# A change to a kernel

A Trainium2 kernel in Tile. Each change is traced through the code before it is run; then its result is given, and at the end why.

## The inputs

From the reference program:

~~~python
D_MODEL = 1024
BATCH = 1
SEQ = 1024
DEPTH = 1
DEC_BATCH = 8
DEC_SEQ = 1
PAST_LEN = 8192
PAGE_SIZE = 128
HEAD_DIM = 64
C_RWKV = 3 * D_MODEL // 8
C_HGRN = 3 * D_MODEL // 8
C_LRU = D_MODEL - C_RWKV - C_HGRN
D_MIX = C_RWKV + C_HGRN + C_LRU
RWKV_HEADS = C_RWKV // HEAD_DIM
HGRN_HEADS = C_HGRN // HEAD_DIM
HGRN_KDIM = 64
HGRN_FDIM = HGRN_HEADS * HGRN_KDIM
HGRN_CHUNK = 64
LRU_BLOCKS = 4
LRU_BLOCK = C_LRU // LRU_BLOCKS
CONV_WIDTH = 4
LRU_C = 8.0
W_LORA = 64
A_LORA = 64
G_LORA = 128
RWKV_COLS = 3 * C_RWKV + W_LORA + A_LORA + G_LORA
HGRN_COLS = 2 * HGRN_FDIM + 2 * C_HGRN
LRU_COLS = 2 * C_LRU
C_IN = RWKV_COLS + HGRN_COLS + LRU_COLS
D_FF = 4 * D_MODEL
NORM_EPS = 1e-6
GN_EPS = 64e-5
kernel_name = 'hybrid_rwkv7_hgrn2_rglru_decode_step'
F32 = jnp.float32
_first_inputs = setup_inputs
_narrow_inputs = setup_inputs
~~~

The reference program's inputs, by name, type and shape:

~~~text
x_prompt: float32 [1, 1024, 1024]
x_sample: float32 [8, 1, 1024]
state_wkv: float32 [1, 8, 6, 64, 64]
state_shift: float32 [1, 8, 1024]
state_hgrn: float32 [1, 8, 6, 64, 64]
state_lru: float32 [1, 8, 256]
state_conv: float32 [1, 8, 3, 256]
norm1_g: float32 [1, 1024]
w_in: float32 [1, 1024, 3456]
mu_shift: float32 [1, 1408]
rwkv_w0: float32 [1, 384]
rwkv_w_up: float32 [1, 64, 384]
rwkv_a0: float32 [1, 384]
rwkv_a_up: float32 [1, 64, 384]
rwkv_g_up: float32 [1, 128, 384]
rwkv_k_k: float32 [1, 384]
rwkv_k_a: float32 [1, 384]
rwkv_r_k: float32 [1, 6, 64]
rwkv_ln_w: float32 [1, 384]
rwkv_ln_b: float32 [1, 384]
hgrn_lb: float32 [1, 384]
hgrn_norm_g: float32 [1, 384]
lru_conv_w: float32 [1, 4, 256]
lru_conv_b: float32 [1, 256]
lru_wa: float32 [1, 4, 64, 64]
lru_ba: float32 [1, 256]
lru_wx: float32 [1, 4, 64, 64]
lru_bx: float32 [1, 256]
lru_lambda: float32 [1, 256]
w_out: float32 [1, 1024, 1024]
norm2_g: float32 [1, 1024]
mlp_w1: float32 [1, 1024, 4096]
mlp_w2: float32 [1, 4096, 1024]
final_g: float32 [1024]
~~~

## The kernel

This version passes the check below. Parts that the changes do not touch are left out, as marked.

~~~python
import math
from contextlib import ExitStack
import concourse.bass as bass
import concourse.tile as tile
from concourse import mybir
from concourse.masks import make_identity
from concourse._compat import with_exitstack
F32 = mybir.dt.float32
F32R = mybir.dt.float32r
I32 = mybir.dt.int32
AF = mybir.ActivationFunctionType
ALU = mybir.AluOpType
AX = mybir.AxisListType
PSUM = bass.MemoryType.PSUM
P = 128
D = 1024
KT = 8
T = 1024
NB = 8
TS = T + NB
TP = TS + NB
CH = ((0, 512), (512, 256), (768, 264))
HT = 512
HW = HT + NB
QT = 256
NQ = QT // 64
C = 64
NCK = HT // C
EPS = 1e-6
GN_EPS = 64e-5
DECAY = 0.5 * math.exp(-0.5)
FF = 4096
FB = 4
RPM, HPM = 6, 8
L_EV, L_OPS, D1, D2, D3, D4, D5, D6, D7, D8, D9, D10, D11, D12, D13, D14, D15, D16, D17, D18, D19, D20, D21, D22, D23, D24, D25, D26, D27, D28, D29, D30, D31, D32, D33, D34, D35, D36, D37, D38, D39, D40, D41, D42, L_N0, L_RB = 1.59, 2.88, 2, 10.6, 3.9, 1.6, 1.6, 1.6, 6.4, 1.6, 0.5, 1.6, 4.5, 2.08, 2.6, 1.6, 1.6, 1.4, 1.4, 3.04, 6, 1.6, 1.5, 3, 1.45, 2, 3, 0.8, 2, 2.6, 4, 4, 4, 1.6, 1.6, 6.31, 1.6, 3.3, 3, 0.99, 9.63, 1.6, 2.2, 1.1, 7.82, 0.54
N_WARM = 10
SOON = tuple(f"in{col}_0" for col in (1152, 1280, 0, 384, 768)) + tuple(f"out{m}_1" for m in range(8)) + ("w1_0", "w1_1")
PRI = [-100, 0, 0, 300, 300, 300, 100, 300]
ORDER = [[(x[0], int(x[1])) for x in half.split()] for half in ("r0 w0 l0 h0 r1 l1 h1 r2 h2", "w0 r0 h0 r1 h1 l0 r2 h2 l1")]
NFB = FF // (FB * P)
COL_R, COL_K, COL_V, COL_WA, COL_G = 0, 384, 768, 1152, 1280
COL_HQ, COL_HF, COL_HI, COL_HG = 1408, 1792, 2176, 2560
COL_LX, COL_LG = 2944, 3200
@with_exitstack
def kernel_body(ctx: ExitStack, tc: tile.TileContext, i, o):
    nc = tc.nc
    V, S, G, PE = nc.vector, nc.scalar, nc.gpsimd, nc.tensor
    act = S.activation
    const = ctx.enter_context(tc.tile_pool(name="const", bufs=1))
    psum = ctx.enter_context(tc.tile_pool(name="psum", bufs=1, space=PSUM))
    wpool = ctx.enter_context(tc.tile_pool(name="wpool", bufs=2))
    PS_BUFS = {"big": 2, "ra": 2, "ch": 1, "o": 1, "h": 2}
    def ps(tag, name):
        return psum.tile([P, 512], F32, tag=tag, name=name, bufs=PS_BUFS[tag])
    now = [0.0]
    done = {}
    def mm(out, lhsT, rhs, start=True, stop=True):
        n, m = rhs.free_size(), lhsT.free_size()
        now[0] += n / 2400 if rhs.dtype == F32R else 0.19 if n < 16 else max(n, m) / (600 if m > 64 else 800)
        PE.matmul(out, lhsT, rhs, start=start, stop=stop)
    def tr(out, in_, idn):
        now[0] += 0.11
        PE.transpose(out, in_, idn)
    def ev(key, delay=1.5):
        done[key] = now[0] + delay
    def weave(streams, filler, to_the_end=False):
        live = [[g, 0.0, None, p] for g, p in zip(streams + [filler], PRI)]
        fill = live[-1]
        def ready(s):
            if s[2] is not None:
                if callable(s[2]):
                    if not s[2]():
                        return None
                    s[1], s[2] = now[0], None
                elif s[2] in done:
                    s[1], s[2] = max(s[1], done[s[2]]), None
                else:
                    return None
            return s[1]
        while live if to_the_end else len(live) > 1:
            r = [(ready(s), q, s) for q, s in enumerate(live)]
            r = [x for x in r if x[0] is not None]
            assert r, [s[2] for s in live]
            c = [x for x in r if x[2] is not fill and x[0] <= now[0]] or [x for x in r if x[2] is fill and x[0] <= now[0]]
            if not c:
                now[0] = min(x[0] for x in r)
                continue
            s = min(c)[2]
            try:
                with tc.high_priority(offset=s[3]):
                    w = next(s[0])
            except StopIteration:
                live.remove(s)
                continue
            if isinstance(w, (int, float)):
                s[1] = now[0] + w
            else:
                s[1], s[2] = now[0], w
    def bc(ap, shape):
        return ap.to_broadcast(shape)
    mhalf = const.tile([P, 32], F32, name="mhalf")
    G.memset(mhalf, -0.5)
    def rpow(ap):
        e = mhalf[0:ap.shape[0], 0:ap.free_size()]
        G.tensor_tensor(ap, ap, e if len(ap.shape) == 2 else e.rearrange("p (a b) -> p a b", b=ap.shape[2]), op=ALU.pow)
    mixp = ctx.enter_context(tc.tile_pool(name="mixp", bufs=1, side="right"))
    mix = [mixp.tile([P, TP], F32, name=f"mix{k}") for k in range(KT)]
    XC = ((0, HT), (HT, HT + 2 * NB))
    vt = const.tile([P, i["vecs"].shape[1]], F32, name="vt")
    nc.scalar.dma_start(vt, i["vecs"])
    def x_cols(k, hf):
        return mix[k][:, XC[hf][0]:XC[hf][0] + XC[hf][1]]
    def x_load(hf, ks=range(KT), place=lambda ins: ins):
        for k in ks:
            place(nc.sync.dma_start(x_cols(k, hf), i["xt"][k * P:(k + 1) * P, XC[hf][0]:XC[hf][0] + XC[hf][1]]))
    ident = const.tile([P, P], F32, name="ident")
    make_identity(nc, ident)
    bones = const.tile([P, P], F32, name="bones")
# ... lines 119 to 122 left out
    cmask = const.tile([P, 9, 64], F32, name="cmask")
    id64, smask, lmask = cmask[:, 0, :], cmask[:, 1:3, :], cmask[:, 3:9, :]
    rmask = const.tile([P, NQ, C], F32, name="rmask")
# ... lines 126 to 128 left out
    ones = const.tile([P, 1], F32, name="ones")
    V.memset(ones, 1.0)
    def lm(l, n):
        return bc(lmask[:, l, None, :].bitcast(I32), [P, n, 64])
    at = {}
    nrow = 0
    for name, n in zip((x for x, _ in VECS), (8, 11, 3, 3, 3, 3, 3, 3, 3, 3, 3, 8, 2, 2, 2, 2, 8)):
        at[name] = nrow
        nrow += n
    def vec(name, k, n=1):
        return vt[:, at[name] + k:at[name] + k + n]
    def derived(name, src, n, m, a):
        t = const.tile([P, n], F32, name=name)
        V.tensor_scalar(t, vec(src, 0, n), m, a, op0=ALU.mult, op1=ALU.add)
        return t
# ... lines 144 to 151 left out
    lb = const.tile([P, 3], F32, name="lb")
    lb2 = const.tile([P, 3], F32, name="lb2")
    fA = const.tile([P, 3], F32, name="fA")
    fB = const.tile([P, 3], F32, name="fB")
# ... lines 156 to 162 left out
    nfA = const.tile([P, 3], F32, name="nfA")
    V.tensor_scalar(nfA, fA, -1.0, None, op0=ALU.mult)
    sp2 = const.tile([P, 2], F32, name="sp2")
    sp_e = const.tile([P, 2], F32, name="sp_e")
    sp_q = const.tile([P, 2], F32, name="sp_q")
    sp_s = const.tile([P, 2], F32, name="sp_s")
# ... lines 169 to 182 left out
    nsp2 = const.tile([P, 2], F32, name="nsp2")
    V.tensor_scalar(nsp2, sp2, -2.0, None, op0=ALU.mult)
    wup, aup = (const.tile([P, 384], F32, name=nm) for nm in ("wup", "aup"))
    G.memset(wup[64:128], 0.0)
    G.memset(aup[0:64], 0.0)
    gup = const.tile([P, 384], F32, name="gup")
    small = ctx.enter_context(tc.tile_pool(name="small", bufs=2))
    def inv_root(src, n, scale, eps, name):
        a = small.tile([P, 32], F32, tag="ir", name=f"ir_{name}", bufs=4)
        V.tensor_scalar(a[:, :n], src, scale, eps, op0=ALU.mult, op1=ALU.add)
        rpow(a[:, :n])
        return a
    def head_inv_root(sq, n, name, tag, floor, tmp):
        pc = ps(tag, f"pc_{name}")
        nt = n // P
        for t in range(nt):
            mm(pc[:, 2 * t:2 * t + 2], sq[:, t * P:(t + 1) * P], bones2)
        a = small.tile([P, 2 * nt], F32, tag="ir_kk", name=f"ir_{name}", bufs=1)
        V.tensor_scalar(a, pc[:, :2 * nt], floor, None, op0=ALU.max)
        rpow(a)
        V.tensor_copy(tmp.rearrange("p (x c) -> p x c", c=64), bc(a[:, :, None], [P, 2 * nt, 64]))
        yield D1
        pb = ps(tag, f"pb_{name}")
        for t in range(nt):
            tr(pb[:, t * P:(t + 1) * P], tmp[:, t * P:(t + 1) * P], ident)
        return pb[:, 0:n]
    def load_w(src, name, kt=KT, wpool=wpool, dst=None, parts=1):
        raw = wpool.tile([P, kt, P], F32, tag=f"raw{kt}", name=f"raw_{name}", bufs=1 if kt == KT else 2)
        wh, wl = dst or (wpool.tile([P, kt, P], F32R, tag=f"{q}{kt}", name=f"{q}_{name}", bufs=2) for q in ("wh", "wl"))
        for g in range(parts):
            ks = slice(g * kt // parts, (g + 1) * kt // parts)
            nc.sync.dma_start(raw[:, ks], src[:, ks])
            act(wh[:, ks], raw[:, ks], AF.Copy)
            if name in SOON:
                V.tensor_tensor(wl[:, ks], raw[:, ks], wh[:, ks], op=ALU.subtract)
            else:
                act(wl[:, ks], wh[:, ks].bitcast(F32), AF.Copy, scale=-1.0)
                G.dma_start(wl[:, ks], src[:, ks], accum_op=ALU.add)
        return wh, wl
    def dense_steps(out, wh, wl, xh, xl, ks=range(KT), first=True, last=True):
        n = 0
        for k in ks:
            for a, b in ((wh, xh), (wh, xl), (wl, xh)):
                mm(out, a[:, k, :], b(k), start=first and n == 0, stop=last and n == 3 * len(ks) - 1)
                n += 1
                if n % 2 == 0:
                    yield 0.0
    def run(steps):
        for _ in steps:
            pass
    def dense(*args, **kw):
        run(dense_steps(*args, **kw))
    phase1 = ExitStack()
    xnp = ctx.enter_context(tc.tile_pool(name="xnp", bufs=1))
    rwp = phase1.enter_context(tc.tile_pool(name="rwp", bufs=1))
    phase0 = ExitStack()
    hgp = phase0.enter_context(tc.tile_pool(name="hgp", bufs=1, side="right"))
    xh, xl = [], []
    def warm(n):
        pt = ps("big", "warm")
        for _ in range(n):
            mm(pt[:, 0:P], ident, ident)
    def norm1(hf):
        n = HT + hf * NB
        pc = ps("h", f"xc{hf}")
        nt = 4 + hf
        a = small.tile([P, 8], F32, tag="ir_x", name=f"ir_x{hf}", bufs=1)
        G.memset(a, 1.0)
        for k in range(KT):
            x = x_cols(k, hf)[:, :n]
            tag = ("xc", "b", "att", "kh", "qe", "kt", "kq", "kq")[k] if hf == 0 else "kq" if k else "xc"
            sq = hgp.tile([P, HW if tag in ("xc", "kq") else HT], F32, tag=tag, name=f"xsq{hf}_{k}", bufs=2 if tag == "kq" else 1)[:, :n]
# ... lines 255 to 281 left out
        rs = hgp.tile([P, HW], F32, tag="kq", name="xrb", bufs=2)
# ... lines 283 to 288 left out
    def xn_cols(hf):
        n = XC[hf][1]
        xh[:] = [xnp.tile([P, HT + 16], F32R, tag=f"xh{k}", name=f"xh{k}") for k in range(KT)]
        xl[:] = [xnp.tile([P, HT + 16], F32R, tag=f"xl{k}", name=f"xl{k}") for k in range(KT)]
        for k in range(KT):
            g = vec("g1", k) if hf == 0 else 1.0
            act(xh[k][:, :n], x_cols(k, hf), AF.Identity, scale=g)
            V.scalar_tensor_tensor(xl[k][:, :n], x_cols(k, hf), g, xh[k][:, :n].bitcast(F32), op0=ALU.mult, op1=ALU.subtract)
    def shift_out():
        sh = small.tile([P, KT, 1 + NB], F32, tag="sh", name="sh", bufs=1)
        for k in range(KT):
            G.tensor_copy(sh[:, k, :], mix[k][:, T - 1:TS])
        nc.gpsimd.dma_start(o["shift"], sh)
    HCH = (((0, 512),), ((0, 256), (256, 264)))
    free = {"pm": RPM, "hpm": HPM}
    def take(tag):
        yield lambda: free[tag] > 0
        free[tag] -= 1
    ahead = []
    def ask_w():
        if ahead:
            nxt = ahead[0]()
            ahead[0] = lambda: nxt
    def next_w(ask=True):
        w = ahead.pop(0)()
        if ask:
            ask_w()
        return w
    rb0 = mix[dict(r=0, h=3, l=6)[ORDER[0][-1][0]] + ORDER[0][-1][1]][:, 0:HT]
    early = {}
    def project(hf, col, c0, n, bank="big"):
        pt = ps(bank, f"in{col}_{hf}_{c0}")
        yield from dense_steps(pt[:, :n], *ws_[0], lambda k: xh[k][:, c0:c0 + n], lambda k: xl[k][:, c0:c0 + n])
        return pt[:, :n]
    def take_out(hf, out, pt):
        if hf == 0:
            V.tensor_tensor(out, pt, rb0, op=ALU.mult)
        else:
            S.copy(out, pt)
    ws_ = [None]
    def in_proj(hf, col, evac, shift=False):
        if (hf, col) not in early:
            ws_[0] = next_w()
        for c0, n in HCH[hf]:
            if shift and c0 + n == HW:
                n += NB
            pt = early.pop((hf, col), None)
            if pt is None:
                pt = yield from project(hf, col, c0, n)
            if hf == 0 and ("rb",) not in done:
                yield ("rb",)
            evac(pt, c0, n)
    bnd = const.tile([P, 11], F32, name="bnd")
    def shifted(hf, col, name, out, tag, bufs):
        k = col // P
        pr = rwp.tile([P, HT + 16], F32, tag="praw", name=f"praw_{name}", bufs=1)
        pm = rwp.tile([P, HW], F32, tag=tag, name=f"pm_{name}", bufs=bufs)
        def evac(pt, c0, n):
            take_out(hf, pr[:, c0:c0 + n], pt)
        yield from in_proj(hf, col, evac, shift=True)
# ... lines 349 to 360 left out
    sm = {nm: hgp.tile([P, 3, NB], F32, name=f"sm_{nm}") for nm in "rkv"}
    def rw_lora(_, hf):
        n = HT if hf == 0 else HW
        x = []
        yield from shifted(hf, COL_WA, f"wa{hf}", x, "xwa", 2)
        act(x[0][0:64, :n], x[0][0:64, :n], AF.Tanh)
        yield from shifted(hf, COL_G, f"xg{hf}", x, "xg", 2)
        act(x[1][:, :n], x[1][:, :n], AF.Tanh, scale=0.5)
        G.tensor_scalar(x[1][:, :n], x[1][:, :n], 0.5, 0.5, op0=ALU.mult, op1=ALU.add)
        lora[hf] = x
        ev(("lora", hf), 3.0)
    def rw_proj(j, hf):
        x = []
        for nm, col in (("r", COL_R), ("k", COL_K), ("v", COL_V)):
            yield from take("pm")
            yield from shifted(hf, col + j * P, f"{nm}{j}_{hf}", x, "pm", RPM)
            if hf == 1:
                G.tensor_copy(sm[nm][:, j, :], x[-1][:, HT:HW])
        rkv[j, hf] = x
        ev(("rkv", j, hf), 4.0)
    rw_state = [None, None, None]
    rw_st = [[rwp.tile([P, C], F32, name=f"st{j}_{q}") for q in range(2)] for j in range(3)]
    kz = rwp.tile([P, 2, NQ, 2, C], F32, name="kz")
    az = rwp.tile([P, NQ, 2, C], F32, name="az")
    yz = rwp.tile([P, NQ, 2, C], F32, name="yz")
# ... lines 386 to 388 left out
    PARTS = [(j, hf, qt) for hf in range(2) for j in range(3) for qt in range(2)]
    live = {}
    def w2(tag, n, bufs=2, name=None):
        return rwp.tile([P, QT], F32, tag=tag, name=f"{name or tag}_{n}", bufs=bufs)
    def units():
        for c in range(NQ):
            for h in range(2):
                yield c, h, brow[h], slice(c * C, c * C + C)
    def twice(ap):
        return bc(ap.rearrange("p (c t) -> p c t", t=C)[:, :, None, :], [P, ap.shape[1] // C, 2, C])
    def rw_operands(q):
        j, hf, qt = PARTS[q]
        n = f"{j}_{hf}_{qt}"
        q0 = qt * QT
        qs = slice(q0, q0 + QT)
        jc = slice(j * P, (j + 1) * P)
        yield ("lora", hf)
        yield ("rkv", j, hf)
        xwa, _ = lora[hf]
        r, k, v = rkv[j, hf]
        def ck(ap):
            return ap.rearrange("p (c t) -> p c t", t=C)
        def heads_of(out, pt):
            for h, b in enumerate(brow):
                S.copy(out[b], pt[b].rearrange("p (c h x) -> p c h x", h=2, x=C)[:, :, h])
        r_, k_, v_ = r[:, qs], k[:, qs], v[:, qs]
        t1, t2, t3, t4 = (w2(f"t{u}", n, 1) for u in range(1, 5))
        act(t2, k_, AF.Square, scale=vec("kk", j))
        pw = ps("o", f"pw_{n}")
        mm(pw[:, 0:QT], wup[:, jc], xwa[:, qs])
        act(t1, pw[:, 0:QT], AF.Tanh, bias=hw0[:, j:j + 1], scale=0.5)
        V.tensor_scalar(t1, t1, -DECAY, -DECAY, op0=ALU.mult, op1=ALU.add)
        yield D4
        pn = yield from head_inv_root(t2, QT, f"kk{n}", "o", 1e-24, t4)
        V.scalar_tensor_tensor(t4, k_, vec("kk", j), pn, op0=ALU.mult, op1=ALU.mult)
        V.tensor_tensor_scan(t2, rmask_f, t1, 0.0, op0=ALU.mult, op1=ALU.add)
        yield D5
        pa = ps("o", f"pa_{n}")
        mm(pa[:, 0:QT], aup[:, jc], xwa[:, qs])
        act(t3, pa[:, 0:QT], AF.Tanh, bias=ha0[:, j:j + 1], scale=0.5)
        if q >= 3:
            yield ("C", q - 3)
        if q >= 1:
            yield ("sc", q - 1)
        yield D6
        ee = rwp.tile([P, NQ, C + 1], F32, tag="ee", name=f"ee_{n}", bufs=1)
        wc = rwp.tile([P, NQ], F32, tag="wc", name=f"wc_{n}", bufs=3)
        ar = rwp.tile([P, NQ, 2, C], F32, tag="ar", name=f"ar_{n}", bufs=3)
        bt = rwp.tile([P, NQ, P], F32, tag="bt", name=f"bt_{n}", bufs=3)
        kt = rwp.tile([P, NQ, C], F32, tag="kt", name=f"kt_{n}", bufs=1)
        vr = rwp.tile([P, NQ, C], F32, tag="vr", name=f"vr_{n}", bufs=3)
        G.memset(ee[:, :, 0:1], 1.0)
        act(ee[:, :, 1:C + 1], ck(t2), AF.Exp)
        act(t1, t2, AF.Exp, scale=-1.0)
        V.tensor_copy(wc, ee[:, :, C])
        pt = ps("o", f"vT_{n}")
# ... lines 445 to 447 left out
        heads_of(vr, pt)
        V.scalar_tensor_tensor(t2, t3, 1.0, t4, op0=ALU.add, op1=ALU.mult)
        for h, b in enumerate(brow):
            V.scalar_tensor_tensor(kz[b, 0, :, h], ck(t2[b]), 0.5, ck(t1[b]), op0=ALU.mult, op1=ALU.mult)
        V.tensor_scalar(t3, t3, hka[:, j:j + 1], omka[:, j:j + 1], op0=ALU.mult, op1=ALU.add)
        V.tensor_tensor(t3, t3, k_, op=ALU.mult)
        for h, b in enumerate(brow):
            V.tensor_tensor(kz[b, 1, :, h], ck(t3[b]), ck(t1[b]), op=ALU.mult)
        V.scalar_tensor_tensor(ar[:, :, 0, :], ck(t4), -1.0, ee[:, :, 0:C], op0=ALU.mult, op1=ALU.mult)
        V.tensor_tensor(ar[:, :, 1, :], ck(r_), ee[:, :, 1:C + 1], op=ALU.mult)
        ev(("A", q), L_OPS)
        V.scalar_tensor_tensor(t2, r_, vec("rk", j), t3, op0=ALU.mult, op1=ALU.mult)
        yield D7
        pt = ps("o", f"bt_{n}")
        for c in range(NQ):
            tr(pt[:, c * P:(c + 1) * P], kz[:, 0, c].rearrange("p h t -> p (h t)"), ident)
        S.copy(bt, pt.rearrange("p (c x) -> p c x", x=P))
        yield D4
        pt = ps("o", f"kt_{n}")
        for c in range(NQ):
            tr(pt[:, c * P:(c + 1) * P], kz[:, 1, c].rearrange("p h t -> p (h t)"), ident)
        heads_of(kt, pt)
        if q >= 2:
            yield ("P", q - 2)
        yield D8
        bo = w2("bo", n)
        pb = ps("o", f"bonus_{n}")[:, 0:QT]
        mm(pb, bones, t2)
        V.tensor_tensor(bo, pb, v_, op=ALU.mult)
        if qt == 1:
            free["pm"] += 3
        live[q] = dict(wc=wc, ar=ar, bt=bt, kt=kt, vr=vr, bo=bo)
        ev(("A2", q), L_EV)
        yield D9
    def rw_inverse(q):
        j, hf, qt = PARTS[q]
        n = f"{j}_{hf}_{qt}"
        yield ("A2", q)
        wc, ar, kt, vr = (live[q][x] for x in ("wc", "ar", "kt", "vr"))
        sr = rwp.tile([P, 2, NQ, C], F32, tag="sr", name=f"sr_{n}", bufs=3)
        sa, ym, xm, mv, kv = (w2(nm, n, u).rearrange("p (u t) -> p u t", t=C) for nm, u in (("sa", 2), ("ym", 3), ("xm", 2), ("mv", 3), ("kv", 3)))
        (S.copy if q < 2 else G.tensor_copy)(ym, bc(id64[:, None, :], [P, NQ, C]))
        for g in range(2):
            pt = ps("ra", f"sc{g}_{n}")
# ... lines 492 to 498 left out
            if g == 0:
                yield D10
        ev(("sc", q), 0.0)
        ymf, xmf = (t.rearrange("p u t -> p (u t)") for t in (ym, xm))
        V.transpose(xmf, ymf)
        yield D11
        for l in range(1, 6):
            last = l == 5
            wm = w2("wm", n, 2, f"wm{l}")
            wm3 = wm.rearrange("p (u t) -> p u t", t=C)
            pw = ps("ra", f"W{l}_{n}")
# ... lines 510 to 532 left out
            pt = ps("ra", f"Y{l}_{n}")[:, 0:QT]
# ... lines 534 to 551 left out
        live[q].update(sr=sr, ym=ym, mv=mv, kv=kv)
        ev(("B", q), L_EV)
        yield D15
    def rw_chain(q):
        j, hf, qt = PARTS[q]
# ... lines 557 to 562 left out
        pt = ps("ch", f"ch_{n}")
        pa, pu, pst = (pt[:, u * C:u * C + C] for u in range(3))
# ... lines 565 to 567 left out
        for c in range(NQ):
# ... lines 569 to 571 left out
            if st is not None:
                mm(pa, az[:, c].rearrange("p h t -> p (h t)"), st)
                rh = rwp.tile([P, C], F32, tag="rh", name=f"rh{c}_{n}", bufs=1)
# ... lines 575 to 580 left out
            sn = rw_st[j][qt] if c == NQ - 1 else rwp.tile([P, C], F32, tag="st", name=f"st{c}_{n}", bufs=4)
            ws = kv[:, c]
            if st is not None:
                ws = rwp.tile([P, C], F32, tag="ws", name=f"ws{c}_{n}", bufs=1)
# ... lines 585 to 588 left out
            if c == NQ - 1:
# ... lines 590 to 595 left out
                ot = rwp.tile([P, NQ, 2, C], F32, tag="ot", name=f"ot_{n}", bufs=1)
                raw = w2("raw", n, 1)
                sums = small.tile([P, 2, NQ], F32, tag="gs", name=f"gs_{n}", bufs=2)
# ... lines 599 to 601 left out
                ev(("C", q), 0.5)
            yield D18
        if hf == 1 and qt == 1:
            nc.gpsimd.dma_start(o["p_wkv"][j], rw_state[j])
    def rw_finish(q):
        j, hf, qt = PARTS[q]
        n = f"{j}_{hf}_{qt}"
        yield ("C", q)
        om = mix[j][:, hf * HT + qt * QT:hf * HT + qt * QT + QT]
        ot, raw, sums, bo = (live[q][x] for x in ("ot", "raw", "sums", "bo"))
        V.tensor_scalar(sums[:, 0], sums[:, 0], -1.0 / 64.0, None, op0=ALU.mult)
        sq = small.tile([P, 64], F32, tag="gsq", name=f"gsq_{n}", bufs=1)
        for g in range(NQ):
            act(sq, raw[:, g * 64:(g + 1) * 64], AF.Square, bias=sums[:, 0, g:g + 1],
                accum_out=sums[:, 1, g:g + 1])
        V.tensor_scalar(sums[:, 1], sums[:, 1], 1.0 / 64.0, GN_EPS, op0=ALU.mult, op1=ALU.add)
        rpow(sums[:, 1])
        for g in range(NQ):
            V.tensor_scalar(ot[:, g], bc(raw[:, None, g * 64:(g + 1) * 64], [P, 2, C]), sums[:, 0, g:g + 1], sums[:, 1, g:g + 1],
                            op0=ALU.add, op1=ALU.mult)
        yield D19
        pt = ps("o", f"oT_{n}")
        for c in range(NQ):
            tr(pt[:, c * P:(c + 1) * P], ot[:, c].rearrange("p h t -> p (h t)"), ident)
        ev(("N", q), 0.0)
# ... lines 627 to 629 left out
        del live[q]
        yield D20
        pg = ps("o", f"gate_{n}")[:, 0:QT]
        mm(pg, gup[:, j * P:(j + 1) * P], lora[hf][1][:, qt * QT:qt * QT + QT])
        V.scalar_tensor_tensor(om, om, vec("lnb", j), pg, op0=ALU.add, op1=ALU.mult)
        ev(("P", q), L_EV)
    def rw_sample_lora():
        tcol = slice(HT, HW)
        xwa, sg = lora[1]
        out = hgp.tile([P, 3, 3, NB], F32, name="s_lora")
        for q, (w, x) in enumerate(((wup, xwa), (aup, xwa), (gup, sg))):
            pl = ps("h", f"s_lora{q}")
            for j in range(3):
                mm(pl[:, j * NB:(j + 1) * NB], w[:, j * P:(j + 1) * P], x[:, tcol])
            V.tensor_copy(out[:, q], pl[:, 0:24].rearrange("p (j b) -> p j b", b=NB))
        return out
    def rw_sample(j, lora):
        yield ("rkv", j, 1)
        def t1(name):
            return hgp.tile([P, NB], F32, tag=f"s_{name}", name=f"s_{name}{j}")
        def sv(name):
            return vec(name, j)
        B3 = [P, NB, 64]
        st = hgp.tile(B3, F32, tag="kh", name=f"s_st{j}", bufs=1)
        tm = hgp.tile(B3, F32, tag="qe", name=f"s_tm{j}", bufs=1)
        dg = hgp.tile(B3, F32, tag="kt", name=f"s_dg{j}", bufs=1)
# ... lines 656 to 661 left out
        V.tensor_scalar(a, a, 0.5, 0.5, op0=ALU.mult, op1=ALU.add)
        kk, q, kn, ka, bo, os_ = (t1(x) for x in ("kk", "q", "kn", "ka", "bo", "os"))
        r, k, v = (sm[x][:, j, :] for x in "rkv")
        V.tensor_scalar(kk, k, sv("kk"), None, op0=ALU.mult)
        V.tensor_tensor(q, kk, kk, op=ALU.mult)
        G.tensor_tensor(dg, bc(id64[:, None, :], B3), bc(v[:, :, None], B3), op=ALU.mult)
        yield D21
        pn = ps("h", f"s_kk{j}")
# ... lines 670 to 678 left out
        def cols(x):
            return bc(x[:, :, None], B3)
        def sums(x, name):
            pd = ps("h", f"rows_{name}{j}")
            mm(pd, bones, x.rearrange("p b v -> p (b v)"))
            return pd.rearrange("p (b v) -> p b v", v=64)
        V.tensor_tensor(tm, st, cols(kk), op=ALU.mult)
# ... lines 686 to 703 left out
        pn = ps("h", f"s_mean{j}")
# ... lines 705 to 708 left out
        pn = ps("h", f"s_var{j}")
# ... lines 710 to 718 left out
    def hp_tile(name):
        return hgp.tile([P, HW + 3], F32, tag="hpm", name=name, bufs=HPM)
# ... lines 721 to 727 left out
                def evac_f(pt, c0, n):
                    x = t[:, c0:c0 + n]
                    if hf == 0:
                        take_out(hf, x, pt)
                    act(x, pt if hf else x, AF.Tanh, scale=0.5)
                yield from in_proj(hf, COL_HF + j * P, evac_f)
            elif w == "g":
                def evac_g(pt, c0, n):
                    if hf == 0:
                        take_out(hf, pt, pt)
                    act(t[:, c0:c0 + n], pt, AF.Tanh, scale=0.5)
                    V.scalar_tensor_tensor(t[:, c0:c0 + n], t[:, c0:c0 + n], 1.0, pt, op0=ALU.add, op1=ALU.mult)
# ... lines 740 to 746 left out
    rqs = [hgp.tile([P, 2, HT // 2], F32, name=f"rq{q}") for q in range(2)]
# ... lines 748 to 750 left out
    def hg_run(j, hf):
        yield ("hg", j, hf)
        th, q, iv, gs = hgin[j, hf]
        lf = hgp.tile([P, HW], F32, tag="kq", name=f"lf{j}_{hf}", bufs=2)[:, 0:HT]
        A, B = fA[:, j:j + 1], fB[:, j:j + 1]
# ... lines 756 to 758 left out
        if hf == 1:
            fs = small.tile([P, NB], F32, tag="hfs", name=f"hfs{j}")
# ... lines 761 to 768 left out
    def hg_finish(j, om, x, gsv):
        V.scalar_tensor_tensor(om, x, hhg[:, j:j + 1], gsv, op0=ALU.mult, op1=ALU.mult)
    def hg_half(j, hf, lf, kin, q, iv, gs):
# ... lines 772 to 775 left out
        b = pool.tile([P, NCK, C], F32, tag="b", name=f"b_{n}", bufs=1)
        bf = b.rearrange("p c t -> p (c t)")
        for c0 in (0, QT):
            V.tensor_tensor_scan(bf[:, c0:c0 + QT], rmask_f, lf[:, c0:c0 + QT], 0.0, op0=ALU.mult, op1=ALU.add)
        att = pool.tile([P, 2, NCK // 2, C], F32, tag="att", name=f"att_{n}", bufs=1)
        A4 = [P, 2, NCK // 2, C]
        def scaled(l):
            hh = 1 << l
            kq = pool.tile([P, HW], F32, tag="kq", name=f"kq{l}_{n}", bufs=2)[:, 0:HT]
# ... lines 785 to 799 left out
        def gram(l, kq, rq):
            hh = 1 << l
            pt = ps("h", f"gram{l}_{n}")[:, 0:4 * C]
            pt4 = pt.rearrange("p (h c t) -> p h c t", h=2, t=C // 2)
            for c in range(NCK):
                op_ = slice((c % 2) * 64, (c % 2) * 64 + 64)
                mm(pt4[op_, :, c // 2, :], kq[:, c * C:(c + 1) * C], rq[:, :, c * C // 2:(c + 1) * C // 2])
            V.copy_predicated(att.rearrange("p h c (m r j) -> p (h c) m r j", r=2, j=hh)[:, :, :, 1, :],
                              bc(lmask[:, l, :].rearrange("p (m r j) -> p m r j", r=2, j=hh)[:, None, :, 1, :].bitcast(I32),
                                 [P, NCK, C // (2 * hh), hh]),
                              pt.rearrange("p (x m j) -> p x m j", x=NCK, j=hh))
        vt_ = pool.tile([P, 4, P], F32, tag="vt", name=f"vt_{n}", bufs=1)
        pt = ps("h", f"hvT_{n}")
# ... lines 813 to 815 left out
        qk = pool.tile([P, HT], F32, tag="kh", name=f"qk_{n}", bufs=1)
# ... lines 817 to 831 left out
        wl_ = pool.tile([P, NCK], F32, tag="wl", name=f"wl_{n}", bufs=1)
        act(wl_, b[:, :, C - 1], AF.Exp)
        kh = pool.tile([P, NCK, C], F32, tag="kh", name=f"kh_{n}", bufs=1)
# ... lines 835 to 838 left out
        qe = pool.tile([P, NCK, C], F32, tag="qe", name=f"qe_{n}", bufs=1)
# ... lines 840 to 848 left out
        kt = pool.tile([P, 4, P], F32, tag="kt", name=f"kt_{n}", bufs=1)
        pt = ps("h", f"hkT_{n}")
# ... lines 851 to 859 left out
        ad = pool.tile([P, 2, 4 * C], F32, tag="kh", name=f"ad_{n}", bufs=1)
# ... lines 861 to 863 left out
        for c in range(NCK):
            st = hg_state[j]
            pc = ad[:, c % 2, (c // 2) * C:(c // 2 + 1) * C]
            sn = pool.tile([P, C], F32, tag="hst", name=f"hst{c}_{n}", bufs=9)
# ... lines 868 to 886 left out
        sums = small.tile([P, NCK], F32, tag="hs", name=f"hs_{n}", bufs=2)
        ot = pool.tile([P, HT], F32, tag="qe", name=f"hot_{n}", bufs=1)
# ... lines 889 to 895 left out
        pt = ps("h", f"hoT_{n}")
# ... lines 897 to 900 left out
    def hg_sample(j, fs, kin, q, iv, gs):
        pool = hgp
        B3 = [P, NB, 64]
        st = pool.tile(B3, F32, tag="kh", name=f"hsst{j}", bufs=1)
        nc.gpsimd.dma_start(st, i["hgrn"][j])
        dg = pool.tile(B3, F32, tag="kt", name=f"hsdg{j}", bufs=1)
# ... lines 907 to 922 left out
        sq = small.tile([P, NB], F32, tag="hssq", name=f"hssq{j}")
        V.tensor_tensor(sq, om, om, op=ALU.mult)
# ... lines 925 to 930 left out
    lcar = const.tile([P, 2, 4], F32, name="lcar")
# ... lines 932 to 942 left out
        def evac_g(pt, c0, n):
            take_out(hf, gl[:, c0:c0 + n], pt)
            act(gq[:, c0:c0 + n], gl[:, c0:c0 + n], AF.Square)
# ... lines 946 to 948 left out
    def lru(t, hf):
# ... lines 950 to 953 left out
        def f(ap):
            return ap[:, 0:n]
# ... lines 956 to 959 left out
        def cw(j):
            return vec("cw", 2 * j + t)
        xc = hgp.tile([P, HW], F32, tag="xc", name=f"lxc{t}_{hf}", bufs=1)
# ... lines 963 to 970 left out
        else:
            so = small.tile([P, 36], F32, tag="lso", name=f"lso{t}", bufs=1)
# ... lines 973 to 976 left out
        rt, it = xb, gq
        yield D39
        for g, (dst, bias) in enumerate(((rt, hba), (it, hbx))):
            for c0, w in (((0, 512),) if hf == 0 else ((0, 260), (260, 260))):
                pt = ps("o", f"lg{t}_{g}_{hf}_{c0}")
                mm(pt[:, 0:w], lruw[:, 2 * g + t, :], xc[:, c0:c0 + w])
                act(dst[:, c0:c0 + w], pt[:, 0:w], AF.Tanh, bias=bias[:, t:t + 1], scale=0.5)
                yield D40
        V.scalar_tensor_tensor(f(xc), f(it), 1.0, f(xc), op0=ALU.add, op1=ALU.mult)
        m = gq
# ... lines 987 to 1008 left out
    OCH = (CH[0:1], CH[1:3])
    acc = {}
    KS = (0, 1, 3, 4, 6, 7, 2, 5)
    def mixed(k, hf):
        if k < 3:
            return [("P", 6 * hf + 2 * k + 1)] + [("HG", k, 1)] * hf
        return [("HG", k - 3, hf) if k < 6 else ("LRU", k - 6, hf)]
    def out_proj(hf):
        s0, n = hf * HT, HT if hf == 0 else HW
        mh = [xnp.tile([P, HT + 16], F32R, tag=f"xh{k}", name=f"mh{k}") for k in range(KT)]
        ml = [xnp.tile([P, HT + 16], F32R, tag=f"xl{k}", name=f"ml{k}") for k in range(KT)]
        def split(ks):
            for k in ks:
                for key in mixed(k, hf):
                    yield key
                act(mh[k][:, :n], mix[k][:, s0:s0 + n], AF.Copy)
                V.tensor_tensor(ml[k][:, :n], mix[k][:, s0:s0 + n], mh[k][:, :n].bitcast(F32), op=ALU.subtract)
        def evac(m, c0, cn, pt, xt):
            xm = x2[m][:, c0:c0 + cn]
            V.tensor_tensor(xm, pt[:, :cn], xt, op=ALU.add)
            a = acc[c0][:, :cn]
            if m == 0:
                act(a, xm, AF.Square)
            else:
                sq = rwp.tile([P, HW], F32, tag="pm", name=f"sq{m}_{c0}", bufs=RPM)
                act(sq[:, :cn], xm, AF.Square)
                V.tensor_tensor(a, a, sq[:, :cn], op=ALU.add)
            if m == KT - 1:
                ev(("acc", c0), 2.5)
        def load(m):
            ws[m] = next_w(m + 1 < lead or m >= lead)
            xts[m] = rwp.tile([P, HW], F32, tag="pm", name=f"xr{m}_{hf}", bufs=RPM)
            nc.gpsimd.dma_start(xts[m][:, :n], i["xt"][m * P:(m + 1) * P, s0:s0 + n])
        yield from split(KS[:6])
        lead = 1 + hf
        ws, pts = {}, {}
        def part(m, ks):
            for c0, cn in OCH[hf]:
                if ks[0] == KS[0]:
                    pts[m, c0] = ps("ra" if m == 1 and lead == 2 else "big", f"out{m}_{c0}")
                lc = slice(c0 - s0, c0 - s0 + cn)
                yield from dense_steps(pts[m, c0][:, :cn], *ws[m], lambda k: mh[k][:, lc], lambda k: ml[k][:, lc], ks,
                                       first=ks[0] == KS[0], last=ks[-1] == KS[-1])
                if ks[-1] == KS[-1]:
                    evac(m, c0, cn, pts[m, c0], xts[m][:, lc])
        xts = {}
        for m in range(lead):
            load(m)
            yield from part(m, KS[:6])
        yield from split(KS[6:])
        if hf == 1:
            yield ("end",)
        for m in range(KT):
            if m >= lead:
                load(m)
            yield from part(m, KS[6:] if m < lead else KS)
            if m < lead:
                ask_w()
    def norm2(c0, n, tmp):
        yield ("acc", c0)
        pc = ps("ch", f"nc_{c0}")
        nt = (n + P - 1) // P
        a = small.tile([P, 8], F32, tag="ir_n", name=f"ir_n{c0}", bufs=3)
        G.memset(a, 1.0)
        for t in range(nt):
            w = min(P, n - t * P)
            mm(pc[0:w, t:t + 1], acc[c0][:, t * P:t * P + w], ones)
        V.tensor_scalar(a[:, 0:n // P], pc[:, 0:n // P], 1.0 / D, EPS, op0=ALU.mult, op1=ALU.add)
        if n % P:
            V.tensor_scalar(a[0:n % P, nt - 1:nt], pc[0:n % P, nt - 1:nt], 1.0 / D, EPS, op0=ALU.mult, op1=ALU.add)
        rpow(a[:, 0:nt])
        yield D41
        rb = ps("h" if c0 == 768 else "o", f"nb_{c0}")
        for t0 in range(0, n, P):
            w = min(P, n - t0)
            mm(rb[:, t0:t0 + w], bc(a[0:w, t0 // P:t0 // P + 1], [w, P]), ident[0:w, 0:w])
        for k in range(KT):
# ... lines 1086 to 1089 left out
            E = V if k % 2 else G
            E.tensor_tensor(l, tt[:, :n], h.bitcast(F32), op=ALU.subtract)
            yield D42
        ev(("nh", c0), 3.0)
    lruw = const.tile([P, 4, P], F32, name="lruw")
    G.memset(lruw, 0.0)
    cst = const.tile([P, 2, 32], F32, name="lcst")
    def cols(group, j):
        return [c + j * P for c in dict(w=(COL_WA, COL_G), r=(COL_R, COL_K, COL_V), h=(COL_HF, COL_HQ, COL_HI, COL_HG),
                                        l=(COL_LX, COL_LG))[group]]
    def projections():
        for col, bank in zip((col for group, j in ORDER[0] for col in cols(group, j)), ("big", "big", "o")):
            ws_[0] = next_w()
            early[0, col] = yield from project(0, col, 0, HT, bank)
        for hf in range(2):
            for group, j in ORDER[hf]:
# ... lines 1106 to 1118 left out
        acc[0] = rwp.tile([P, HT + 16], F32, tag="praw", name="acc0", bufs=1)
        yield from out_proj(0)
        yield from middle()
    def each(f, *args):
        for a in args:
            yield from f(*a)
    def hgrn():
        yield from norm1(0)
        yield ("x", 1)
        yield from norm1(1)
        for hf in range(2):
            if hf == 1:
                yield ("lora", 1)
                s_lora = rw_sample_lora()
            for j in range(3):
                if hf == 1:
                    yield from rw_sample(j, s_lora)
                yield from hg_run(j, hf)
    NP = [(q,) for q in range(len(PARTS))]
    def start():
        ahead.extend((lambda col=col, hf=hf: load_w(i["w_in"][col // P], f"in{col}_{hf}", parts=2 if not hf and col == COL_WA else 1))
                     for hf in range(2) for group, j in ORDER[hf] for col in cols(group, j))
        ahead.extend((lambda m=m, hf=hf: load_w(i["w_out"][m], f"out{m}_{hf}")) for hf in range(2) for m in range(KT))
        ahead.extend((lambda f=f: load_w(i["w1"][f], f"w1_{f}")) for f in range(2))
        with tc.high_priority(offset=2000):
            ask_w()
            x_load(0)
            xn_cols(0)
        warm(N_WARM)
    later = []
    def nhl(k, c0, n):
        if c0 == 0:
            return nh0[k], nl0[k]
        if not later:
            later.extend([xnp.tile([P, HT + 16], F32R, tag=f"{t}{q}", name=f"n{t}{q}") for q in range(KT)] for t in ("xh", "xl"))
        return (later[q][k][:, c0 - HT:c0 - HT + n] for q in range(2))
    mlps = []
    def middle():
        yield from out_proj(1)
        phase1.close()
        mlps.append(ctx.enter_context(tc.tile_pool(name="mlp", bufs=1, reuse_waits="tile")))
        mlp = mlps[0]
        mlps.append(mlp.tile([P, D], F32, name="fg"))
        nc.gpsimd.dma_start(mlps[1], i["final_g"].partition_broadcast(P))
        us = [up_tile(*next_w()) for f in range(2)]
        for c in CH:
            for f in range(2):
                yield ("nh", c[0])
                yield from up_chunk(f, us[f], *c)
        mlps.append(us)
    def up_tile(wh, wl):
        return [mlps[0].tile([P, TS], F32R, tag=t, name=t, bufs=5) for t in ("hh", "hl")] + [wh, wl]
    def up_chunk(f, u, c0, n):
        hh, hl, wh, wl = u
        pt = ps("big", f"up{f}_{c0}")
        yield from dense_steps(pt[:, :n], wh, wl, lambda k: nhl_(k, c0, n)[0], lambda k: nhl_(k, c0, n)[1])
        rl = mlps[0].tile([P, 512], F32, tag="rl", name=f"rl{f}_{c0}", bufs=2)
        act(rl[:, :n], pt[:, :n], AF.Relu)
        V.scalar_tensor_tensor(rl[:, :n], pt[:, :n], 0.0, rl[:, :n], op0=ALU.max, op1=ALU.mult)
        act(hh[:, c0:c0 + n], rl[:, :n], AF.Copy)
        V.tensor_tensor(hl[:, c0:c0 + n], rl[:, :n], hh[:, c0:c0 + n].bitcast(F32), op=ALU.subtract)
    def nhl_(k, c0, n):
        return tuple(nhl(k, c0, n))
    def norms():
        yield from norm2(*CH[0], lambda nm: rwp.tile([P, HW], F32, tag="pm", name=nm, bufs=RPM))
        for c in CH[1:]:
            yield from norm2(*c, lambda nm: mlps[0].tile([P, 512], F32, tag="wl4", name=nm, bufs=2))
    with tc.manual_schedule(engines={mybir.EngineType.PE}):
# ... lines 1187 to 1192 left out
        nhp = ctx.enter_context(tc.tile_pool(name="nhp", bufs=1, side="right", reuse_waits="tile"))
        nh0, nl0 = ([nhp.tile([P, HT], F32R, name=f"{q}0_{k}") for k in range(KT)] for q in ("nh", "nl"))
        for c0, n in CH[1:]:
            acc[c0] = nhp.tile([P, 264], F32, name=f"acc{c0}")
        weave([norms()], dense_work, to_the_end=True)
    mlp, fg, first = mlps
    def whole(f):
        u = up_tile(*load_w(i["w1"][f], f"w1_{f}"))
        for c in CH:
            run(up_chunk(f, u, *c))
        return u[:2]
    def final_banks(t):
        if t == 8:
            return [ps("ch", f"fin{t}_0"), ps("o", f"fin{t}_1")]
        return [ps("ra" if t % 2 else "h", f"fin{t}_{g}") for g in range(2)]
    def final_rows(t, m, pts):
        n = P if t < 8 else NB
        tr(pts[m // 4][0:n, m % 4 * P:(m % 4 + 1) * P], x2[m][:, t * P:t * P + n], ident)
    def final_tiles(t):
        ss = small.tile([P, 2], F32, tag="fss", name=f"fss{t}", bufs=3)
        if t == 8:
            return ss, [mlp.tile([P, 512], F32, tag="rl", name=f"yt{t}", bufs=2) for g in range(2)]
        yt = mlp.tile([P, D], F32, tag="yt", name=f"yt{t}", bufs=2)
        return ss, [yt[:, g * 512:(g + 1) * 512] for g in range(2)]
    def final_squares(t, g, pts, ss, yt):
        n = P if t < 8 else NB
        act(yt[g][0:n], pts[g][0:n, :], AF.Square, scale=1.0 / 32.0, accum_out=ss[0:n, g:g + 1])
# ... lines 1220 to 1232 left out
    def down(b, m, wh, wl, cols):
        for c0, n in cols:
            pt = ps("big", f"dn{b}_{m}_{c0}")
            dense(pt[:, :n], wh, wl, lambda k: hid[k][0][:, c0:c0 + n], lambda k: hid[k][1][:, c0:c0 + n], range(FB))
            V.tensor_tensor(x2[m][:, c0:c0 + n], x2[m][:, c0:c0 + n], pt[:, :n], op=ALU.add)
    def w_down(b, m):
        return i["w2"][b, m]
# ... lines 1240 to 1247 left out
    for m in range(KT):
        if m < 6:
            tag = ("wh8", "wl8", "raw8", "wl8", "wh8", "last")[m]
            w = (mlp if m == 5 else wpool).tile([P, 2, FB, P], F32R, tag=tag, name=f"w2_{m}", bufs=2 if tag[0] == "w" else 1)
# ... lines 1252 to 1254 left out
    for c0, n in CH:
        tiles = range(c0 // P, (c0 + n + P - 1) // P)
# ... lines 1257 to 1272 left out
VECS = (("g1", "norm1_g"), ("mu", "mu_shift"), ("w0", "rwkv_w0"), ("a0", "rwkv_a0"), ("kk", "rwkv_k_k"), ("ka", "rwkv_k_a"),
        ("rk", "rwkv_r_k"), ("lnw", "rwkv_ln_w"), ("lnb", "rwkv_ln_b"), ("lb", "hgrn_lb"), ("hg", "hgrn_norm_g"),
        ("cw", "lru_conv_w"), ("cb", "lru_conv_b"), ("ba", "lru_ba"), ("bx", "lru_bx"), ("lam", "lru_lambda"), ("g2", "norm2_g"))
_OUTS = [("y_prompt", (T, D)), ("y_sample", (NB, D)), ("shift", (P, KT, 1 + NB)), ("p_wkv", (3, P, 64)), ("p_hgrn", (3, P, 64)),
         ("lru", (2, P, 36)), ("s_wkv", (3, P, NB, 64)), ("s_hgrn", (3, P, NB, 64))]
def column_tiles(np, w, rows):
    r, c = w.shape
    return w.reshape(r // rows, rows // P, P, c // P, P).transpose(0, 3, 2, 1, 4)
def lay_out(np, a):
    def heads(x):
        return x.reshape(NB, 3, 2, 64, 64).transpose(1, 2, 3, 0, 4).reshape(3, P, NB, 64)
# ... lines 1284 to 1298 left out
def outputs(np, r):
    def heads(x):
        return x.reshape(3, 2, 64, NB, 64).transpose(3, 0, 1, 2, 4).reshape(1, NB, 6, 64, 64)
    sh = r["shift"].transpose(2, 1, 0).reshape(1 + NB, D)
    wkv = r["p_wkv"].reshape(1, 1, 6, 64, 64)
    lru = r["lru"].reshape(256, 36)
    out = (r["y_prompt"][None], r["y_sample"][:, None], wkv.swapaxes(3, 4), sh[None, None, 0], r["p_hgrn"].reshape(1, 1, 6, 64, 64),
           lru[:, 0][None, None], lru[:, 9:12].T[None, None], heads(r["s_wkv"]).swapaxes(3, 4), sh[None, 1:], heads(r["s_hgrn"]),
           lru[:, 1:9].T[None], lru[:, 12:].reshape(256, NB, 3).transpose(1, 2, 0)[None])
    return tuple(np.ascontiguousarray(x) for x in out)
def build(arrays):
    import concourse.bacc as bacc
    nc = bacc.Bacc("TRN2", target_bir_lowering=False, num_devices=1, dynamic_dma_scratch_size=2048)
    i = {n: nc.dram_tensor(f"in_{n}", x.shape, mybir.dt.from_np(x.dtype), kind="ExternalInput").ap() for n, x in arrays.items()}
    o = {n: nc.dram_tensor(f"out_{n}", shape, F32, kind="ExternalOutput").ap() for n, shape in _OUTS}
    with tile.TileContext(nc, schedule_with_timeline_sim=True) as tc:
        kernel_body(tc, i, o)
    return nc
def kernel(**inputs):
    import numpy as np
    from concourse.bass_utils import run_bass_kernel_spmd
    arrays = {n: np.ascontiguousarray(x) for n, x in lay_out(np, {n: np.asarray(x) for n, x in inputs.items()}).items()}
    nc = build(arrays)
    r = run_bass_kernel_spmd(nc, [{f"in_{n}": x for n, x in arrays.items()}], core_ids=[0]).results[0]
    return outputs(np, {n: r[f"out_{n}"] for n, _ in _OUTS})
~~~

## The check

Each version is built for the chip and then run in the instruction-level simulator with its race detector on. The run must end, and the outputs must be finite and agree with the reference within bounds. A version can fail by a data race, a semaphore race, a deadlock, NaN or inf, wrong values, a read of memory that it has not written, or a refusal by the build. The simulator fills memory that was never written with NaN and refuses most reads of bytes that still belong to an earlier tile. Tile gives a tile its slot at its first write; tiles of one tag take their slots in the order in which the code first writes them, while other ready work may be reordered; a deadlock over slots is found when the kernel is built.

## Change 1, to the kernel above

~~~diff
--- before.py
+++ after.py
@@ -32,9 +32,11 @@
 FF = 4096
 FB = 4
 RPM, HPM = 6, 8
-L_EV, L_OPS, D1, D2, D3, D4, D5, D6, D7, D8, D9, D10, D11, D12, D13, D14, D15, D16, D17, D18, D19, D20, D21, D22, D23, D24, D25, D26, D27, D28, D29, D30, D31, D32, D33, D34, D35, D36, D37, D38, D39, D40, D41, D42, L_N0, L_RB = 1.59, 2.88, 2, 10.6, 3.9, 1.6, 1.6, 1.6, 6.4, 1.6, 0.5, 1.6, 4.5, 2.08, 2.6, 1.6, 1.6, 1.4, 1.4, 3.04, 6, 1.6, 1.5, 3, 1.45, 2, 3, 0.8, 2, 2.6, 4, 4, 4, 1.6, 1.6, 6.31, 1.6, 3.3, 3, 0.99, 9.63, 1.6, 2.2, 1.1, 7.82, 0.54
+L_EV, L_OPS, D1, D2, D3, D4, D5, D6, D7, D8, D9, D10, D11, D12, D13, D14, D15, D16, D17, D18, D19, D20, D21, D22, D23, D24, D25, D26, D27, D28, D29, D30, D31, D32, D33, D34, D35, D36, D37, D38, D39, D40, D41, D42, L_N0, L_RB, L_O = 1.59, 2.88, 3.2, 10.6, 3.9, 1.6, 1.6, 1.6, 6.4, 1.6, 0.5, 1.6, 4.5, 2.08, 2.6, 1.6, 1.6, 1.8, 1.6, 3.8, 8.5, 1.6, 1.5, 3, 1.45, 2, 3, 0.8, 2, 2.6, 4, 4, 4, 1.6, 1.6, 6.31, 1.6, 3.3, 3, 0.99, 9.63, 1.6, 2.2, 1.1, 7.82, 0.54, 1.6
 N_WARM = 10
-SOON = tuple(f"in{col}_0" for col in (1152, 1280, 0, 384, 768)) + tuple(f"out{m}_1" for m in range(8)) + ("w1_0", "w1_1")
+HOLD = 1.5
+SOON = tuple(f"in{col}_0" for col in (1152, 1280, 0, 384, 768, 2944, 3200, 1408, 1792, 2176, 2560)) + \
+    ("out0_0", "out1_0") + tuple(f"out{m}_1" for m in range(8)) + tuple(f"w1_{f}" for f in range(4))
 PRI = [-100, 0, 0, 300, 300, 300, 100, 300]
 ORDER = [[(x[0], int(x[1])) for x in half.split()] for half in ("r0 w0 l0 h0 r1 l1 h1 r2 h2", "w0 r0 h0 r1 h1 l0 r2 h2 l1")]
 NFB = FF // (FB * P)
@@ -61,11 +63,19 @@
     def tr(out, in_, idn):
         now[0] += 0.11
         PE.transpose(out, in_, idn)
+    o_busy = [0.0]
+    def bank_o(name):
+        while now[0] < o_busy[0]:
+            yield o_busy[0] - now[0]
+        return ps("o", name)
+    def used_o(delay=L_O):
+        o_busy[0] = now[0] + delay
     def ev(key, delay=1.5):
         done[key] = now[0] + delay
     def weave(streams, filler, to_the_end=False):
         live = [[g, 0.0, None, p] for g, p in zip(streams + [filler], PRI)]
         fill = live[-1]
+        last = fill
         def ready(s):
             if s[2] is not None:
                 if callable(s[2]):
@@ -85,7 +95,9 @@
             if not c:
                 now[0] = min(x[0] for x in r)
                 continue
-            s = min(c)[2]
+            if last is fill and len(c) == 1 and c[0][2] is not fill and now[0] - c[0][0] < HOLD and ("in",) not in done:
+                c = [x for x in r if x[2] is fill and x[0] <= now[0]] or c
+            s = last = min(c)[2]
             try:
                 with tc.high_priority(offset=s[3]):
                     w = next(s[0])
@@ -192,19 +204,21 @@
         V.tensor_scalar(a[:, :n], src, scale, eps, op0=ALU.mult, op1=ALU.add)
         rpow(a[:, :n])
         return a
-    def head_inv_root(sq, n, name, tag, floor, tmp):
-        pc = ps(tag, f"pc_{name}")
+    def head_inv_root(sq, n, name, floor, tmp):
+        pc = yield from bank_o(f"pc_{name}")
         nt = n // P
         for t in range(nt):
             mm(pc[:, 2 * t:2 * t + 2], sq[:, t * P:(t + 1) * P], bones2)
+        used_o()
         a = small.tile([P, 2 * nt], F32, tag="ir_kk", name=f"ir_{name}", bufs=1)
         V.tensor_scalar(a, pc[:, :2 * nt], floor, None, op0=ALU.max)
         rpow(a)
         V.tensor_copy(tmp.rearrange("p (x c) -> p x c", c=64), bc(a[:, :, None], [P, 2 * nt, 64]))
         yield D1
-        pb = ps(tag, f"pb_{name}")
+        pb = yield from bank_o(f"pb_{name}")
         for t in range(nt):
             tr(pb[:, t * P:(t + 1) * P], tmp[:, t * P:(t + 1) * P], ident)
+        used_o()
         return pb[:, 0:n]
     def load_w(src, name, kt=KT, wpool=wpool, dst=None, parts=1):
         raw = wpool.tile([P, kt, P], F32, tag=f"raw{kt}", name=f"raw_{name}", bufs=1 if kt == KT else 2)
@@ -414,17 +428,19 @@
         r_, k_, v_ = r[:, qs], k[:, qs], v[:, qs]
         t1, t2, t3, t4 = (w2(f"t{u}", n, 1) for u in range(1, 5))
         act(t2, k_, AF.Square, scale=vec("kk", j))
-        pw = ps("o", f"pw_{n}")
+        pw = yield from bank_o(f"pw_{n}")
         mm(pw[:, 0:QT], wup[:, jc], xwa[:, qs])
+        used_o()
         act(t1, pw[:, 0:QT], AF.Tanh, bias=hw0[:, j:j + 1], scale=0.5)
         V.tensor_scalar(t1, t1, -DECAY, -DECAY, op0=ALU.mult, op1=ALU.add)
         yield D4
-        pn = yield from head_inv_root(t2, QT, f"kk{n}", "o", 1e-24, t4)
+        pn = yield from head_inv_root(t2, QT, f"kk{n}", 1e-24, t4)
         V.scalar_tensor_tensor(t4, k_, vec("kk", j), pn, op0=ALU.mult, op1=ALU.mult)
         V.tensor_tensor_scan(t2, rmask_f, t1, 0.0, op0=ALU.mult, op1=ALU.add)
         yield D5
-        pa = ps("o", f"pa_{n}")
+        pa = yield from bank_o(f"pa_{n}")
         mm(pa[:, 0:QT], aup[:, jc], xwa[:, qs])
+        used_o()
         act(t3, pa[:, 0:QT], AF.Tanh, bias=ha0[:, j:j + 1], scale=0.5)
         if q >= 3:
             yield ("C", q - 3)
@@ -441,10 +457,11 @@
         act(ee[:, :, 1:C + 1], ck(t2), AF.Exp)
         act(t1, t2, AF.Exp, scale=-1.0)
         V.tensor_copy(wc, ee[:, :, C])
-        pt = ps("o", f"vT_{n}")
+        pt = yield from bank_o(f"vT_{n}")
         S.copy(bt.rearrange("p c (h t) -> p c h t", t=C), twice(v_))
         for c in range(NQ):
             tr(pt[:, c * P:(c + 1) * P], bt[:, c], ident)
+        used_o()
         heads_of(vr, pt)
         V.scalar_tensor_tensor(t2, t3, 1.0, t4, op0=ALU.add, op1=ALU.mult)
         for h, b in enumerate(brow):
@@ -458,21 +475,24 @@
         ev(("A", q), L_OPS)
         V.scalar_tensor_tensor(t2, r_, vec("rk", j), t3, op0=ALU.mult, op1=ALU.mult)
         yield D7
-        pt = ps("o", f"bt_{n}")
+        pt = yield from bank_o(f"bt_{n}")
         for c in range(NQ):
             tr(pt[:, c * P:(c + 1) * P], kz[:, 0, c].rearrange("p h t -> p (h t)"), ident)
+        used_o()
         S.copy(bt, pt.rearrange("p (c x) -> p c x", x=P))
         yield D4
-        pt = ps("o", f"kt_{n}")
+        pt = yield from bank_o(f"kt_{n}")
         for c in range(NQ):
             tr(pt[:, c * P:(c + 1) * P], kz[:, 1, c].rearrange("p h t -> p (h t)"), ident)
+        used_o()
         heads_of(kt, pt)
         if q >= 2:
             yield ("P", q - 2)
         yield D8
         bo = w2("bo", n)
-        pb = ps("o", f"bonus_{n}")[:, 0:QT]
+        pb = (yield from bank_o(f"bonus_{n}"))[:, 0:QT]
         mm(pb, bones, t2)
+        used_o()
         V.tensor_tensor(bo, pb, v_, op=ALU.mult)
         if qt == 1:
             free["pm"] += 3
@@ -620,17 +640,19 @@
             V.tensor_scalar(ot[:, g], bc(raw[:, None, g * 64:(g + 1) * 64], [P, 2, C]), sums[:, 0, g:g + 1], sums[:, 1, g:g + 1],
                             op0=ALU.add, op1=ALU.mult)
         yield D19
-        pt = ps("o", f"oT_{n}")
+        pt = yield from bank_o(f"oT_{n}")
         for c in range(NQ):
             tr(pt[:, c * P:(c + 1) * P], ot[:, c].rearrange("p h t -> p (h t)"), ident)
+        used_o()
         ev(("N", q), 0.0)
         for h, b in enumerate(brow):
             V.scalar_tensor_tensor(om[b].rearrange("p (c t) -> p c t", t=C), pt[b].rearrange("p (c h t) -> p c h t", h=2, t=C)[:, :, h],
                                    vec("lnw", j)[b], bo[b].rearrange("p (c t) -> p c t", t=C), op0=ALU.mult, op1=ALU.add)
         del live[q]
         yield D20
-        pg = ps("o", f"gate_{n}")[:, 0:QT]
+        pg = (yield from bank_o(f"gate_{n}"))[:, 0:QT]
         mm(pg, gup[:, j * P:(j + 1) * P], lora[hf][1][:, qt * QT:qt * QT + QT])
+        used_o()
         V.scalar_tensor_tensor(om, om, vec("lnb", j), pg, op0=ALU.add, op1=ALU.mult)
         ev(("P", q), L_EV)
     def rw_sample_lora():
@@ -978,8 +1000,9 @@
         yield D39
         for g, (dst, bias) in enumerate(((rt, hba), (it, hbx))):
             for c0, w in (((0, 512),) if hf == 0 else ((0, 260), (260, 260))):
-                pt = ps("o", f"lg{t}_{g}_{hf}_{c0}")
+                pt = yield from bank_o(f"lg{t}_{g}_{hf}_{c0}")
                 mm(pt[:, 0:w], lruw[:, 2 * g + t, :], xc[:, c0:c0 + w])
+                used_o()
                 act(dst[:, c0:c0 + w], pt[:, 0:w], AF.Tanh, bias=bias[:, t:t + 1], scale=0.5)
                 yield D40
         V.scalar_tensor_tensor(f(xc), f(it), 1.0, f(xc), op0=ALU.add, op1=ALU.mult)
@@ -1054,6 +1077,8 @@
         xts = {}
         for m in range(lead):
             load(m)
+            if m == 1:
+                yield ("B", len(PARTS) - 1)
             yield from part(m, KS[:6])
         yield from split(KS[6:])
         if hf == 1:
@@ -1116,6 +1141,7 @@
             if hf == 0:
                 xn_cols(1)
                 shift_out()
+        done["in",] = now[0]
         acc[0] = rwp.tile([P, HT + 16], F32, tag="praw", name="acc0", bufs=1)
         yield from out_proj(0)
         yield from middle()
~~~

### Trace

1. The diff, hunk by hunk.
   - Constants: D1, D16 to D19 grow, `L_O` is appended, `HOLD = 1.5` is new, and `SOON` gains names.
   - `bank_o` / `used_o`: a Python clock `o_busy` around PSUM tag "o" (one bank).
   - `weave`: `last`, and a rule that may pick the filler.
   - `head_inv_root`: loses `tag`, takes bank "o" twice through `bank_o`.
   - `rw_operands`: pw, pa, vT, bt, kt and bonus through `bank_o`. `rw_finish`: oT and gate. `lru`: lg.
   - `out_proj`: `yield ("B", len(PARTS) - 1)` at m == 1. `projections`: `done["in",] = now[0]`.

2. The unpacking count. The names are L_EV, L_OPS, D1..D42, L_N0, L_RB, L_O, which is 47. The values were 46 and gain 1.6 at the end, after 7.82 and 0.54. Positions hold: D1 = 3.2, D16 = 1.8, D17 = 1.6, D18 = 3.8, D19 = 8.5, D20 = 1.6.

3. Can `bank_o` loop for ever? Say now = 10.0 and `o_busy` = 11.6. It yields 1.6, and `weave` sets `s[1] = now[0] + w`. The stream returns only when `x[0] <= now[0]`, either because other streams advanced `now` or through `now[0] = min(...)`. If rounding left now a hair below 11.6, the next difference is exact for two close floats, and the sum then reaches 11.6. If another stream took the bank meanwhile, `o_busy` moved and the loop yields again, but each such round consumes one of finitely many uses. It ends.

4. Does any "o" tile stay open across a new yield? In `head_inv_root`, pc is written, `used_o()` runs, and `V.tensor_scalar(a, pc...)` is emitted before `yield D1`. pb is returned, and the next line, `V.scalar_tensor_tensor(t4, ... pn ...)`, reads it with no yield between. pw and pa are read by `act` at once. vT is read by `heads_of(vr, pt)`, bt by `S.copy`, kt by `heads_of`, bonus by the bo multiply, oT by the om write, gate by the last om write, and lg by `act`. In each case tile, matmul and reader stand in one uninterrupted stretch, so the single bank is handed on in code order. No stream waits on an event while it owns "o".

5. Calls: every user is itself a generator (`rw_operands`, `rw_finish`, `lru`, `head_inv_root`), so `yield from` is legal. `(yield from bank_o(...))[:, 0:QT]` is parenthesised before indexing. The one printed call of `head_inv_root` has dropped "o". `sq, n, name, floor, tmp` match `t2, QT, name, 1e-24, t4`.

6. Do the new pauses expose a shared buffer? t1..t4, ee, kt and ir_kk belong to the operand stream. kz is also read by `rw_inverse`; its rewrite still comes after `yield ("sc", q - 1)`, and a set event stays set. bo has two slots; its first write still comes after `yield ("P", q - 2)`, where the reader in `rw_finish` precedes that event. ot and raw have one slot; `ev(("N", q), 0.0)` still follows the transposes. The wait that presumably uses N lies in lines left out of `rw_chain`. `free["pm"] += 3` still follows the bonus reader of v. These close in code order.

7. The hold rule. It needs `last is fill`, one ready stream, lateness below 1.5, and ("in",) absent. It replaces `c` by the filler only if that is ready, else `or c` keeps the stream. A filler step from `dense_steps` issues matmuls and advances `now`, so after about 1.5 units the stream gets its turn. A filler parked on an unset key is not in r. `done["in",]` is the key `("in",)`, the same tuple tested. No starvation.

8. The new wait in `out_proj`. For hf = 0, lead = 1 and m takes only 0, so nothing happens. For hf = 1, lead = 2: m = 0 uses "big" for out0_512 and out0_768; at m = 1 the filler waits for ("B", 11), set by `ev(("B", q), L_EV)` in `rw_inverse`. Does part 11 need the filler? Its inputs come from the projections, already complete, and nothing else in the recurrent streams uses "big". So it is reached.
   The wait matters: out1_512 and out1_768 take both "ra" banks and keep them until KS[6:], which needs ("P", 11), hence B 11, which itself uses "ra". The line removes a possible PE-order cycle. If the first weave ends while the filler is parked, all streams are done and B is set.

9. `SOON`. The extra names go through `V.tensor_tensor(wl, raw, wh, subtract)`, the branch which in0_0 already used, with F32 and F32R in SBUF. "w1_2" and "w1_3" match `load_w(i["w1"][f], f"w1_{f}")`. raw8 (one slot) is now held until the Vector read, and the accumulate DMA with its wait goes away; wl keeps one whole writer. wl8 has two slots, with the next weight loaded only as the current one is taken. Values: raw minus wh both ways.

10. A timing-dependent order: xr tiles in `out_proj(0)` use tag "pm" (six slots) without `take`. After hf = 1's projections, the last six pm tiles are r, k, v of j = 1 and j = 2. Those of j = 1 are freed by q = 9. out2_0 needs the bank of out0_0, whose reader needs xr0. Should that be placed on PE before operands of q = 9, the cycle would be real.
    The r2 projection starts only after q = 7's bonus (12 of 18 releases). h2 and l1, six columns of 24 matmuls per chunk, follow before out_proj(0), plus two output tiles before the blocked one. The longer delays and the hold shift this order toward the filler, and the hold lasts at most 1.5 per turn. After ("in",) the hold is off. The printed lines leave a margin of tens of units, but no event line closes it, and the stream list is left out. It stays as a residual risk.

11. PSUM: no bank was added. The Trainium skill says two engines on one bank and quadrant at once raise a collision; Tile's tracking of the "o" tile orders writer and reader as before. SBUF does not grow.

12. Weighing: no certain fault was found. The riskiest new element is the changed PE order around "ra" and "pm". The first is closed by `yield ("B", len(PARTS) - 1)`, the second only by timing. The forecast is a pass, with a slot deadlock at build as the main alternative.

Verdict before the run: it passes the check (chance of passing: 77 in 100).

### Result

The version passed the check. It also gave the right result on a Trainium2 chip.

## Why change 1 passed

A near version deadlocked:

~~~text
DeadlockException: Deadlock detected!
Tile raw_out3_1_9359 (needed by I-9362, InstDMACopy from kernel.py::228) is waiting for a slot of tag 'raw8' of pool 'wpool' (bufs=1); all of that tag's slots are held by raw_out2_1_9324.
Tile wh_out2_1_9325 (needed by I-9328, InstActivation from kernel.py::229) is waiting for a slot of tag 'wh8' of pool 'wpool' (bufs=2); all of that tag's slots are held by wh_out0_1_8531, wh_out1_1_8845.
Tile W1_2_1_1_8974 (needed by I-8975, InstMatmult from kernel.py::62) is waiting for a slot of tag 'ra' of pool 'psum' (bufs=2); all of that tag's slots are held by out1_512_8922, out1_768_8949.
[cut]
~~~

From that version to this one:

~~~diff
--- before.py
+++ after.py
@@ -1078,4 +1078,6 @@
         for m in range(lead):
             load(m)
+            if m == 1:
+                yield ("B", len(PARTS) - 1)
             yield from part(m, KS[:6])
         yield from split(KS[6:])
~~~

The place that could most easily break is `out_proj(1)`, where `lead = 1 + hf` is 2. For m = 1, `part(m, KS[:6])` puts out1_512 and out1_768 in both slots of tag "ra". They stay there until `evac`, after the KS[6:] matmuls. Those follow `split(KS[6:])`, which for k = 2 waits for ("P", 11). P 11 comes from `rw_finish` after ("C", 11), and the chain uses `sr`, `ym`, `mv` and `kv`, which `rw_inverse(11)` finishes just before `ev(("B", q), L_EV)`. `rw_inverse` itself takes "ra" tiles.

The near version shows this cycle. W1_2_1_1, the l = 1 tile of part j 2, hf 1, qt 1 (q = 11), waits for "ra", held by out1_512_8922 and out1_768_8949. The waits of raw_out3_1 and wh_out2_1 are likely consequences, since out0_1 and out1_1 keep their weights until the KS[6:] pass.

`yield ("B", len(PARTS) - 1)`, the only difference, lets the filler write these tiles only after part 11's last "ra" tile. Part 11 needs no output of the filler that is still to come. The rule is the one that the check states: tiles of one tag are first written in the order in which the code writes them.

The trace in hindsight. The forecast was right, and step 8 decided it: it names both "ra" holders, P 11 and B 11. The near run confirms the cycle that the step calls possible.

Step 4 is false at "No stream waits on an event while it owns "o"". The filler's early projection of column 768 takes bank "o" through `project`, is kept in `early`, and is still there when `in_proj` reaches `yield ("rb",)`. It is harmless for `rw_operands`, because ("lora", 0) is set only after r0 is evacuated.

The counts in steps 2 and 10 hold: 47 names, 12 of 18 releases. The pass settles the "pm" doubt of step 10 for this schedule only; it rested partly on the left-out stream list. Step 6 rested on left-out `rw_chain` lines for N. It is also false where it counts `kt` among the tiles of the operand stream: `kt` has one slot, `live[q]` carries it on, and `rw_inverse` unpacks it from there, in a stream whose lines that use it are left out.

To carry over. When one stream opens accumulation tiles that fill every slot of a tag and then waits on an event, check whether the stream that sets the event, or any stream whose events it waits for in turn, still needs that tag, and look for a wait before the first write.
